# A change to a kernel

A Trainium2 kernel in raw Bass. Each change is traced through the code before it is run; then its result is given, and at the end why.

## The inputs

From the reference program:

~~~python
D_MODEL = 1024
BATCH = 1
SEQ = 512
DEPTH = 1
DEC_BATCH = 8
DEC_SEQ = 4
PAST_LEN = 4096
PAGE_SIZE = 128
GLA_HEADS = 4
GLA_DV = D_MODEL // (2 * GLA_HEADS)
GLA_DK = GLA_DV // 2
GLA_RANK = 16
GLA_TAU = 16.0
GLA_CHUNK = 64
GLA_WIDTH = GLA_HEADS * GLA_DV
NSA_HEADS = 8
NSA_KV_HEADS = 2
NSA_GROUP = NSA_HEADS // NSA_KV_HEADS
NSA_HEAD_DIM = D_MODEL // (2 * NSA_HEADS)
NSA_WIDTH = NSA_HEADS * NSA_HEAD_DIM
CMP_BLK = 32
CMP_STRIDE = 16
CMP_HIDDEN = 2 * NSA_HEAD_DIM
SLC_BLK = 64
SLC_TOP_N = 16
WINDOW = 512
NSA_QBLK = 64
FORCE_BONUS = 1e4
NEG = -1e30
MIX_WIDTH = GLA_WIDTH + NSA_WIDTH
D_FF = -(-8 * D_MODEL // (3 * 256)) * 256
ALPHA = (2 * DEPTH) ** 0.25
BETA = (8 * DEPTH) ** -0.25
KV_W = 2 * NSA_KV_HEADS * NSA_HEAD_DIM
IN_SIZES = (GLA_HEADS * GLA_DK, GLA_HEADS * GLA_DK, GLA_WIDTH, GLA_RANK, GLA_WIDTH,
            NSA_WIDTH, KV_W, KV_W, KV_W, 3 * NSA_HEADS)
IN_WIDTH = sum(IN_SIZES)
IN_SPLITS = tuple(int(v) for v in np.cumsum(IN_SIZES)[:-1])
~~~

The reference program's inputs, by name, type and shape:

~~~text
x_prompt: float32 [1, 512, 1024]
x_sample: float32 [8, 4, 1024]
state_gla: float32 [1, 8, 4, 64, 128]
cache_cmp_kv: float32 [1, 320, 128, 2, 2, 64]
cache_slc_kv: float32 [1, 320, 128, 2, 2, 64]
cache_win_kv: float32 [1, 8, 512, 2, 2, 64]
page_table: int32 [8, 32]
c_prompt: float32 [1, 1024]
c_sample: float32 [8, 1024]
ln_in_g: float32 [1024]
ln_in_b: float32 [1024]
w_ada: float32 [1, 1024, 6144]
b_ada: float32 [1, 6144]
w_in: float32 [1, 1024, 2856]
gla_w_a2: float32 [1, 16, 256]
gla_b_a: float32 [1, 256]
gla_norm_g: float32 [1, 128]
cmp_pe: float32 [1, 32, 2, 64]
cmp_w1: float32 [1, 2, 2048, 128]
cmp_b1: float32 [1, 2, 128]
cmp_w2: float32 [1, 2, 128, 64]
w_o: float32 [1, 1024, 1024]
ln1_g: float32 [1, 1024]
ln1_b: float32 [1, 1024]
w_ffn_in: float32 [1, 1024, 5632]
w_ffn_out: float32 [1, 2816, 1024]
ln2_g: float32 [1, 1024]
ln2_b: float32 [1, 1024]
~~~

## The kernel

This version passes the check below. Parts that the changes do not touch are left out, as marked.

~~~python
from contextlib import ExitStack
import concourse.bass as bass
from concourse import mybir
ALU = mybir.AluOpType
ACT = mybir.ActivationFunctionType
F32 = mybir.dt.float32
I32 = mybir.dt.int32
U32 = mybir.dt.uint32
AX = mybir.AxisListType
P = 128
D = 1024
KD = D // P
LP = 512
TT = LP // P
DB, DS = 8, 4
LS = DB * DS
NT = LP + LS
HALF = NT // 2
NC = 1 + DB
# ... lines 20 to 42 left out
NQ = 32
NG = P // NQ
# ... lines 45 to 57 left out
RING, SLOT = 4, 2 * P * KD
N_ADA1, N_IN, N_ADA3, N_O, N_F1, N_F2 = 8, 12, 4, 4, 22, 16
S_IN = N_ADA1
TURNS = N_IN // RING
S_O = S_IN + 2 * N_IN
S_ADA3 = S_O + N_O
S_F1 = S_ADA3 + N_ADA3
S_F2 = S_F1 + N_F1
def build(nc, a, out):
    (y_t, gla_p, gla_s, cmp_p, cmp_s, slc_p, slc_s, win_p, win_s) = out
    gate_scr = nc.dram_tensor("gate_scr", (LS, R, G, 3), F32, kind="Internal").ap()
    with ExitStack() as ctx:
# ... lines 70 to 72 left out
        def sem(name):
            if name not in sems:
                sems[name] = ctx.enter_context(nc.semaphore(name))
            return sems[name]
# ... lines 77 to 79 left out
        W1 = sb("w1", [P, 2, 2, JP, HID])
        RR = sb("ringreg", [P, RING * SLOT])
        RC = sb("creg", [P, SPAN * KVW])
        RS = sb("sreg", [P, SPAN * KVW + 4 * KVW])
        X = RX[:, :].rearrange("p (k t) -> p k t", k=KD)
        XC = RM[:, :].rearrange("p (k t) -> p k t", k=KD)
        MIXT = XC
        U = RC[:, 0:KD * NT].rearrange("p (k t) -> p k t", k=KD)
        xsum = RC[:, 0:NT]
        SQ = RS[:, 0:KD * NT].rearrange("p (k t) -> p k t", k=KD)
        Z = RZ[:, :].rearrange("p (k t) -> p k t", k=ZT)
        HT = Z
        ring = [RR[:, s * SLOT:(s + 1) * SLOT] for s in range(RING)]
        wslot = [r.rearrange("p (k c) -> p k c", k=KD) for r in ring]
        wslot1 = [r.rearrange("p (k h c) -> p k h c", k=KD, h=2) for r in ring]
        ident = sb("ident", [P, P])
        ones = sb("ones", [P, P])
        pen = sb("pen", [P, P])
        mod = sb("mod", [P, 6, KD, NC])
# ... lines 99 to 104 left out
        rstd = sb("rstd", [P, NT])
# ... lines 106 to 139 left out
        PS = ctx.enter_context(nc.psum_tensor("PS", [P, 8, 512], F32))
        dense = [PS[:, 4 + 2 * b:6 + 2 * b, 0:HALF] for b in range(2)]
        stat = [PS[:, 2 * b:2 * b + 2, 0:HALF] for b in range(2)]
        out_acc = stat + dense
        QW = NT // NG
        rows4 = rstd[:, 0:QW]
        def quarters(t):
            return t.rearrange("p (q t) -> p q t", q=NG)
        def halves(t):
            return t.rearrange("p (h t) -> p h t", h=2)
# ... lines 150 to 201 left out
        KT = RZ[:, 0:SPAN * P]
        KTW = RZ[:, 4096:4096 + WIN]
# ... lines 204 to 224 left out
        QT = KD // 2
        TW = RM[:, :].rearrange("p (n k t) -> p n k t", n=4, k=QT)
        SW = W1[:, :, :, :, :].rearrange("p a b j x -> p (a b j x)").rearrange("p (s n k x) -> p s n k x", s=2, n=4, k=QT)
        SWI = RS[:, 0:2 * 4 * QT * P].rearrange("p (s n k x) -> p s n k x", s=2, n=4, k=QT)
        IB = [[RS[:, 4864 + (4 * s + n) * HALF:4864 + (4 * s + n + 1) * HALF] for n in range(4)] for s in range(2)]
        def pair_banks(n):
            return [2 + 3 * (n % 2) + m for m in range(3)]
        FB = [[RS[:, (9 * s + n) * HALF:(9 * s + n + 1) * HALF] for n in range(5)] for s in range(2)]
        FU, FW = ([RS[:, (9 * s + n) * HALF:(9 * s + n + 2) * HALF] for s in range(2)] for n in (5, 7))
        FT = [RS[:, (18 + 2 * s) * HALF:(20 + 2 * s) * HALF] for s in range(2)]
        ff_banks = ((5, 3, 4), (0, 1, 2))
        NPAIR = ZT // 2
        ISUM = {"u2": 1, "u3": 2, "z22": 3, "z12": 4, "z21": 5}
        FSUM = {"u2": 1, "w1": 2, "u3": 3, "up2": 4, "g2": 5, "up1": 6, "w2": 7}
        def ff_sums(i, k, name):
            return i * 7 * RING + 7 * k + FSUM[name] + 5 * NPAIR
        KH = KF // 2
        LH, WH = KH * HALF, KH * P
# ... lines 243 to 250 left out
        HB = [[HT[:, a * KH:(a + 1) * KH, b * HALF:(b + 1) * HALF] for b in range(2)] for a in range(2)]
        T2 = [x.rearrange("p (k t) -> p k t", k=KH) for x in (RS[:, 22 * HALF:22 * HALF + LH], RM[:, 0:LH])]
        T2 = T2 + [HB[0][1], W1[:, :, :, :, :].rearrange("p a b j x -> p (a b j x)")[:, 0:LH].rearrange("p (k t) -> p k t", k=KH)]
# ... lines 254 to 271 left out
        def matmul(o, lhsT, rhs, start, stop, **kw):
            return nc.tensor.matmul(o, lhsT, rhs, start=start, stop=stop, **kw)
        block = ctx.enter_context(nc.Block())
        @block.sync
        def _(sp):
            for n in range(4):
                sp.dma_start(X[:, 2 * n:2 * n + 2, :], a["x_t"][:, 2 * n:2 * n + 2, :]).then_inc(sem(f"x_in{n}"), 16)
            def stretch(src, base, count, views):
                full = count // RING
                with sp.Fori(0, full) as i:
                    for k in range(RING):
                        sp.wait_ge(sem("weights_used"), i * (2 * RING) + 2 * (base + k - RING + 1))
                        s = (base + k) % RING
                        sp.dma_start(views[s], src[bass.ds(i * RING + k, 1)].rearrange("o p x -> p (o x)")
                                     ).then_inc(sem(f"ring_full{s}"), 16)
                for n in range(base + full * RING, base + count):
                    sp.wait_ge(sem("weights_used"), 2 * (n - RING + 1))
                    sp.dma_start(views[n % RING], src[n - base]).then_inc(sem(f"ring_full{n % RING}"), 16)
            for n in range(RING):
                sp.dma_start(ring[n], a["w_ada"][n]).then_inc(sem(f"ring_full{n}"), 16)
            for n in range(RING, N_ADA1):
                sp.wait_ge(sem("weights_used"), 2 * (n - RING + 1))
                sp.dma_start(ring[n % RING], a["w_ada"][n]).then_inc(sem(f"ring_full{n % RING}"), 16)
# ... lines 295 to 297 left out
                        sp.wait_ge(sem("weights_used"), i * 16 + 2 * (n - RING + 1))
# ... lines 299 to 304 left out
            sp.wait_ge(sem("weights_used"), 2 * (n - RING + 1))
            sp.dma_start(ring[n % RING][:, 0:KD * MISC], a["w_misc"]).then_inc(sem(f"ring_full{n % RING}"), 16)
            sp.wait_ge(sem("weights_used"), 2 * (n - RING + 2))
            sp.dma_start(ring[(n + 1) % RING], a["w_ada"][N_ADA1 + N_IN - 1]).then_inc(sem(f"ring_full{(n + 1) % RING}"), 16)
            sp.wait_ge(sem("weights_used"), 2 * S_O)
# ... lines 310 to 344 left out
            batch(0, False)
            with sp.Fori(1, DB) as b:
# ... lines 347 to 354 stand in the diff
                elif n % RING == 0:
                    sp.wait_ge(sem("weights_used"), 2 * S_F2 + 8 * (n // RING - 1))
# ... lines 357 to 366 left out
        def _(pool):
# ... lines 368 to 421 left out
            nc.gpsimd.memset(rmask[:, LP:NT].rearrange("p (c i) -> p c i", i=DS)[:, :, 0:1], 0.0).then_inc(sem("rmask"), 1)
            us = U[:, :, LP:NT].rearrange("p (a k) (b q) -> p a k b q", a=2, q=DS)
# ... lines 424 to 432 stand in the diff
            pool.wait_ge(sem("ln_var"), 1)
            w = wslot[S_IN % RING].rearrange("p (a k) (h c) -> p a h k c", a=2, h=2)
            pool.wait_ge(sem(f"ring_full{S_IN % RING}"), 16 * (S_IN // RING + 1))
# ... lines 436 to 442 left out
            pool.dma_start(W1[:], a["w1"]).then_inc(sem("w1_in"), 16)
# ... lines 444 to 455 left out
            for lo in range(2):
                rows = slice(lo * DK, (lo + 1) * DK)
# ... lines 458 to 509 left out
            w = wslot1[S_F1 % RING].rearrange("p (a k) h c -> p a h k c", a=2)
            pool.wait_ge(sem(f"ring_full{S_F1 % RING}"), 16 * (S_F1 // RING + 1))
            for n, (o, x, y, op) in enumerate(block_sums([SW[:, 0, m] for m in range(4)], w[:, 0, 0], w[:, 1, 0], w[:, 0, 1], w[:, 1, 1])):
# ... lines 513 to 528 stand in the diff
                        pe.wait_ge(sem(f"x_in{k // 2}"), 16)
                    for h in range(2):
                        last = matmul(stat[0][:, h, :], ones[:, :], X[:, k, h * HALF:(h + 1) * HALF], k == 0, k == KD - 1)
                last.then_inc(sem("ln_mean"), 1)
            def ln_var(nth):
                for k in range(KD):
                    pe.wait_ge(sem("ln_sq"), nth * KD + k + 1)
                    for q in range(NG):
                        last = matmul(PS[q * NQ:(q + 1) * NQ, 2, 0:QW], ones[:, 0:NQ], SQ[:, k, q * QW:(q + 1) * QW], k == 0, k == KD - 1)
                last.then_inc(sem("ln_var"), 1)
            def ln_spread(nth):
# ... lines 540 to 545 stand in the diff
            def slot_ready_in_turn(n, i):
                pe.wait_ge(sem(f"ring_full{n % RING}"), i * 32 + 16 * (n // RING + 1))
            def ada(n, a_, bank, i=0):
                if a_ >= 2 or not isinstance(i, int):
                    pe.wait_ge(sem("ada_row"), i * 4 + a_ - 1)
                for c in range(KD):
                    q = c % NG
                    last = matmul(PS[q * NQ:(q + 1) * NQ, bank + a_ % 2, 0:2 * P], cs[:, c, :], wslot[n % RING][:, c, :],
                                  c < NG, c >= KD - NG)
                last.then_inc(sem("weights_used"), 2)
            def ada_turn(a_, bank):
                k = a_ % 4
                for f in range(2):
                    last = matmul(pmods(bank)[:, 2 * k + f, :], ada_rows[a_ % 2][:, f * P:(f + 1) * P], fold[:, :], True, True)
                last.then_inc(sem("ada_t"), 1)
# ... lines 561 to 577 left out
                    pe.wait_ge(sem("ada_row"), k)
# ... lines 579 to 581 left out
            def product(bank, w, src, start):
                for c in range(QT):
                    last = matmul(PS[:, bank, 0:HALF], w(c), src(c), start and c == 0, c == QT - 1, skip_group_check=not start)
                return last
            def row_turn(a_):
                k = a_ % 4
                pe.wait_ge(sem("ada_row"), a_ + 1)
# ... lines 589 to 593 left out
            def in_pair(n):
                a, b, c = pair_banks(n)
                slot = S_IN + 2 * n
                w = wslot[slot % RING]
                sw = SWI[:, n % 2]
                slot_ready(slot, 0, 0)
                def p2():
                    if n == 0:
                        pe.wait_ge(sem("ln_u"), KD // 2)
                        pe.wait_ge(sem("mod_one"), 3 + KD // 2)
                    pe.wait_ge(sem("blk_copy"), 2 * n + 1)
                    product(a, lambda q: w[:, QT + q, 0:P], lambda q: U[:, QT + q, 0:HALF], False).then_inc(sem("blk_prod"), 1)
# ... lines 606 to 611 left out
                last.then_inc(sem("blk_prod"), 1)
# ... lines 613 to 615 left out
                    pe.wait_ge(sem("blk_s"), 2)
                else:
                    pe.wait_ge(sem("blk_s"), 4 * n + 4)
                if n >= 2:
                    pe.wait_ge(sem("blk_sum"), 5 * (n - 2) + ISUM["z21"])
                product(b, lambda q: sw[:, 1, q, :], lambda q: TW[:, 1, q, :], True).then_inc(sem("blk_prod"), 1)
# ... lines 622 to 624 left out
                    pe.wait_ge(sem("blk_sum"), 5 * (n - 2) + ISUM["z12"])
                product(c, lambda q: sw[:, 0, q, :], lambda q: TW[:, 0, q, :], True).then_inc(sem("blk_prod"), 1)
                if n:
                    p2()
                pe.wait_ge(sem("blk_sum"), 5 * n + ISUM["u2"])
                if n == 0:
                    pe.wait_ge(sem("u_s"), 7)
                    pe.wait_ge(sem("blk_s"), 4)
                product(b, lambda q: sw[:, 2, q, :], lambda q: TW[:, 2, q, :], False).then_inc(sem("blk_prod"), 1)
                pe.wait_ge(sem("blk_copy"), 2 * n + 2)
                if n == 0:
                    pe.wait_ge(sem("u_s"), 8)
                product(c, lambda q: sw[:, 3, q, :], lambda q: U[:, QT + q, HALF:NT], False).then_inc(sem("blk_prod"), 1)
                pe.wait_ge(sem("blk_sum"), 5 * n + ISUM["u3"])
                product(b, lambda q: w[:, QT + q, P:2 * P], lambda q: TW[:, 3, q, :], False).then_inc(sem("weights_used"), 2)
# ... lines 640 to 644 left out
                    pe.wait_ge(sem("blk_sum"), 5 * (NPAIR - 2) + ISUM["z21"])
                    wm = ring[(S_IN + 2 * n) % RING][:, 0:KD * MISC].rearrange("p (k c) -> p k c", k=KD)
                    project(lambda c: wm[:, c, :], 1, U, MISC).then_inc(sem("weights_used"), 2)
# ... lines 648 to 653 left out
                last.then_inc(sem("weights_used"), 2)
            row_turn(N_ADA1 + N_IN - 1)
            pe.wait_ge(sem("dense_free"), NPAIR + 1)
            pe.wait_ge(sem("blk_sum"), 5 * NPAIR)
# ... lines 658 to 973 left out
            with pe.Fori(1, DB - 1) as b:
                batch(b, True, True)
# ... lines 976 to 1015 stand in the diff
                return last
            def ffn_in(i, slots):
                for k in slots:
                    a, b, c = ff_banks[k % 2]
                    w = wslot1[(S_F1 + k) % RING]
                    sw = SW[:, k % 2]
# ... lines 1022 to 1028 stand in the diff
                            last = matmul(PS[:, a, 0:HALF], w[:, q, 0, :], U[:, q, 0:HALF], q == 0, q == QT - 1)
                        last.then_inc(sem("blk_prod"), 1)
                    def p2():
                        if head:
# ... lines 1033 to 1050 stand in the diff
                        pe.wait_ge(sem("blk_s"), 4 * NPAIR + 4)
                    product(b, lambda q: sw[:, 2, q, :], lambda q: TW[:, 2, q, :], False).then_inc(sem("blk_prod"), 1)
                    pe.wait_ge(sem("blk_copy"), 2 * NPAIR + i * 2 * RING + 2 * k + 2)
                    product(c, lambda q: sw[:, 3, q, :], lambda q: U[:, QT + q, HALF:NT], False).then_inc(sem("blk_prod"), 1)
                    pe.wait_ge(sem("blk_sum"), ff_sums(i, k + 2, "u3"))
                    product(b, lambda q: w[:, QT + q, 1, :], lambda q: TW[:, 3, q, :], False).then_inc(sem("weights_used"), 2)
# ... lines 1057 to 1059 left out
                ffn_in(i, range(RING))
            ffn_in(full, range(N_F1 - full * RING))
            def long_product(bank, w, src, start, between=None, at=None):
# ... lines 1063 to 1085 stand in the diff
                def slot(m):
                    pe.wait_ge(*o2_in(n, m))
                def s3():
                    pe.wait_ge(sem("blk_s"), BW2 + 4 if n == 0 else BW2 + 3 + 4 * (n + 1))
                    long_product(d, S2k[3], HB[1][1], True).then_inc(sem("blk_prod"), 1)
# ... lines 1091 to 1095 left out
                    pe.wait_ge(sem("blk_sum"), BS2 + 6 * (n - 1))
                slot(0)
                long_product(a, w[0], HB[0][0], True).then_inc(sem("blk_prod"), 1)
                if n == 0:
                    pe.wait_ge(sem("h_ready"), N_F1)
                def p2(between=None):
                    slot(1)
                    pe.wait_ge(sem("blk_copy"), BC2 + n + 1)
                    long_product(a, w[1], HB[1][0], False, between, 6 if between else None).then_inc(sem("blk_prod"), 1)
                last_pair = n == KD // 2 - 1
# ... lines 1106 to 1117 left out
                if n == 0:
                    pe.wait_ge(sem("blk_s"), BW2 + 6)
                long_product(b, S2k[2], T2[2], False).then_inc(sem("blk_prod"), 1)
# ... lines 1121 to 1138 stand in the diff
            def link(ins):
                step[0] += 1
                ins.then_inc(sem("act_step"), 1)
                act.wait_ge(sem("act_step"), step[0])
            def ln_act(nth):
                for k in range(KD):
                    act.wait_ge(sem("ln_cent"), nth * KD + k + 1)
                    nc.scalar.activation(SQ[:, k, :], XC[:, k, :], ACT.Square).then_inc(sem("ln_sq"), 1)
                act.wait_ge(sem("ln_rec"), nth + 1)
                nc.scalar.activation(rows4, rows4, ACT.Sqrt).then_inc(sem("ln_rstd"), 1)
            def modulated(nth, chunk, tiles):
                for k in tiles:
                    act.wait_ge(sem("ln_h"), nth * KD + k + 1)
                    nc.scalar.activation(U[:, k, 0:LP], X[:, k, 0:LP], ACT.Identity, bias=mod[:, chunk, k, 0:1],
                                         scale=mod[:, chunk + 1, k, 0:1]).then_inc(sem("ln_u"), 1)
            def residual(nth, k):
                nc.scalar.activation(X[:, k, :], X[:, k, :], ACT.Identity, bias=lna[:, 2 * nth + 1, k:k + 1],
                                     scale=lna[:, 2 * nth, k:k + 1]).then_inc(sem("x_alpha"), 1)
# ... lines 1157 to 1163 left out
            for n in range(NPAIR):
                first, _, third = pair_banks(n)
                p1, u2, u3, p5 = IB[n % 2]
# ... lines 1167 to 1189 left out
            for t in range(TT + 1):
# ... lines 1191 to 1193 left out
                bank = 4 - 4 * (t % 2)
# ... lines 1195 to 1282 left out
            def hidden_in(b, c, waited):
# ... lines 1284 to 1286 left out
                nc.scalar.activation(HXS.rearrange("p g (n e) -> p g n e", e=2)[:, :, :, 1], middle(c), ACT.Identity,
                                     bias=cbias[:, c:c + 1]).then_inc(sem("cmp_mid"), 1)
# ... lines 1289 to 1298 left out
            def batch(b, odd, waited, more):
# ... lines 1300 to 1333 left out
                for n in range(9):
                    act.wait_ge(sem("kt_t"), b * 9 + n + 1)
                    dst = KT[:, (n - 1) * 512:n * 512] if n else KTW
# ... lines 1337 to 1345 left out
            with act.Fori(0, DB // 2 - 1) as i:
                batch(i * 2 + 1, 1, True, True)
# ... lines 1348 to 1363 stand in the diff
                    act.wait_ge(sem("blk_sum"), ff_sums(i, k + 2, "g2"))
                    nc.scalar.activation(FT[k % 2][:, HALF:NT], g2, ACT.Tanh, scale=0.5).then_inc(sem("ff_th"), 1)
                    if isinstance(i, int) and i == 0:
# ... lines 1367 to 1373 left out
                gate(i, RING)
            gate(full, N_F1 - full * RING)
# ... lines 1376 to 1400 stand in the diff
            step = [0]
            def link(ins):
                step[0] += 1
                ins.then_inc(sem("dve_step"), 1)
                dve.wait_ge(sem("dve_step"), step[0])
            def ada_row(a_, n, bank, i=0):
                dve.wait_ge(sem("weights_used"), i * 16 + 2 * n + 2)
# ... lines 1408 to 1431 stand in the diff
                nc.vector.scalar_tensor_tensor(out=cth, in0=mod[:, chunk + 1], scalar=1.0, in1=shift, op0=ALU.add, op1=ALU.mult).then_inc(sem("mod_one"), 1)
                nc.vector.scalar_tensor_tensor(out=mod[:, chunk + 1], in0=mod[:, chunk + 1], scalar=1.0, in1=gain, op0=ALU.add, op1=ALU.mult
# ... lines 1434 to 1436 left out
            def mod_copy(i, t, c, bank):
                dve.wait_ge(sem("ada_t"), i * 4 + t)
                nc.vector.tensor_tensor(mod[:, bass.ds(c, 1), :, :].rearrange("p o k c -> p (o k) c"), pmods(bank),
                                        bada[:, bass.ds(c, 1), :].rearrange("p o k -> p (o k)").unsqueeze(2).to_broadcast([P, KD, NC]),
                                        ALU.add).then_inc(sem("mod_free"), 1)
# ... lines 1442 to 1475 left out
            def sums(n, w):
# ... lines 1477 to 1849 left out
            batch(DB - 1, True, False)
            step[0] += SPER * DB
# ... lines 1852 to 1886 stand in the diff
            dve.wait_ge(sem("mod_free"), 7)
            def weight_sums(i, k):
                slot = (S_F1 + k) % RING
# ... lines 1890 to 1894 left out
            def hidden(i, n, more):
                for k in range(n):
                    a, b, c = (PS[:, m, 0:HALF] for m in ff_banks[k % 2])
# ... lines 1898 to 1904 stand in the diff
                    dve.wait_ge(sem("ff_th"), i * 2 * RING + 2 * k + 1)
                    nc.vector.scalar_tensor_tensor(out=gw[:, 0:HALF], in0=th[:, 0:HALF], scalar=1.0, in1=a, op0=ALU.add, op1=ALU.mult
                                                   ).then_inc(sem("blk_sum"), 1)
# ... lines 1908 to 1938 left out
            def residual_half(f, h, part):
                x, ga = X[:, f, :], mod[:, 5, f, :]
                lo, hi = ((0, HALF), (HALF, LP))[h]
                last = nc.vector.scalar_tensor_tensor(out=x[:, lo:hi], in0=part[:, 0:hi - lo], scalar=ga[:, 0:1], in1=x[:, lo:hi],
                                                      op0=ALU.mult, op1=ALU.add)
# ... lines 1944 to 1979 stand in the diff
            for m, (x, y) in ((1, (HB[1][1], T2[0])), (2, (HB[1][1], HB[0][1])), (3, (HB[1][0], T2[1]))):
                nc.vector.tensor_tensor(T2[m], x, y, ALU.subtract).then_inc(sem("blk_s"), 1)
                dve.wait_ge(sem("blk_s"), BW2 + 4 + m)
            for n in range(KD // 2):
                a, b, c, d = (PS[:, m, 0:HALF] for m in o2_banks[n % 2])
                p1 = o2p1[n % 2]
# ... lines 1986 to 1988 left out
                last_pair = n == KD // 2 - 1
# ... lines 1990 to 2004 left out
                if n:
                    dve.wait_ge(sem("blk_prod"), o2_product(n, "s3"))
# ... lines 2007 to 2026 stand in the diff
    import concourse.bacc as bacc
    from concourse import mybir as mb
    from concourse.bass_utils import run_bass_kernel_spmd
    v = {k: np.asarray(x) for k, x in inputs.items()}
    def rows(m):
        return m.reshape(-1, KD, P).transpose(2, 1, 0)
    def tiles(w, per):
# ... lines 2034 to 2079 left out
~~~

## The check

Each version is built for the chip and then run in the instruction-level simulator with its race detector on. The run must end, and the outputs must be finite and agree with the reference within bounds. A version can fail by a data race, a semaphore race, a deadlock, NaN or inf, wrong values, a read of memory that it has not written, or a refusal by the build. The simulator fills memory that was never written with NaN and refuses most reads of bytes that still belong to an earlier tile.

## Change 1, to the kernel above

~~~diff
--- before.py
+++ after.py
@@ -347,8 +347,22 @@
                 batch(b, True)
             sp.wait_ge(sem("seg_t"), 16 * DB)
             stretch(a["w_o"], S_O, N_O, ring)
-            stretch(a["w_ada"][N_ADA1 + N_IN:], S_ADA3, N_ADA3, ring)
-            stretch(a["w_f1"], S_F1, N_F1, ring)
+            def ada_load(k):
+                slot = (S_ADA3 + k) % RING
+                sp.wait_ge(sem("wo_tile"), KD + 2 * (k + 1))
+                sp.dma_start(ring[slot], a["w_ada"][N_ADA1 + N_IN + k]).then_inc(sem(f"ring_full{slot}"), 16)
+            def ffn_load(k):
+                slot = (S_F1 + k) % RING
+                sp.wait_ge(sem("weights_used"), 2 * (S_F1 + k - RING + 1))
+                sp.dma_start(ring[slot], a["w_f1"][k]).then_inc(sem(f"ring_full{slot}"), 16)
+            ada_load(0)
+            ada_load(1)
+            ffn_load(0)
+            ada_load(2)
+            ada_load(3)
+            for k in range(1, RING):
+                ffn_load(k)
+            stretch(a["w_f1"][RING:], S_F1 + RING, N_F1 - RING, ring)
             for n in range(N_F2):
                 if n < RING:
                     sp.wait_ge(sem("weights_used"), 2 * (S_F2 + n - RING + 1))
@@ -424,9 +438,9 @@
             xs = X[:, :, LP:NT].rearrange("p (a k) (b q) -> p a k b q", a=2, q=DS)
             ms = mod[:, :, :, 1:NC].rearrange("p c (a k) b -> p c a k b", a=2)
             shp = [P, QT, DB, DS]
-            def sample_u(nth, chunk, n):
+            def sample_u(turn, chunk, n):
                 for a_ in range(2):
-                    pool.wait_ge(sem("ln_h"), nth * KD + QT * (a_ + 1))
+                    pool.wait_ge(sem("ln_h"), turn * KD + QT * (a_ + 1))
                     nc.gpsimd.tensor_tensor(us[:, a_], xs[:, a_], ms[:, chunk + 1, a_].unsqueeze(3).to_broadcast(shp), ALU.mult).then_inc(sem("u_s"), 1)
                     pool.wait_ge(sem("u_s"), n + 2 * a_ + 1)
                     nc.gpsimd.tensor_tensor(us[:, a_], us[:, a_], ms[:, chunk, a_].unsqueeze(3).to_broadcast(shp), ALU.add).then_inc(sem("u_s"), 1)
@@ -513,16 +527,11 @@
                 nc.gpsimd.tensor_tensor(o, x, y, op).then_inc(sem("u_s"), 1)
                 pool.wait_ge(sem("u_s"), n + 9)
             pool.wait_ge(sem("mod_one"), 7 + KD // 2)
-            sample_u(1, 3, 12)
+            sample_u(2, 3, 12)
             pool.wait_ge(sem("h_ready"), KH)
             nc.gpsimd.tensor_tensor(T2[0], HB[0][1], HB[0][0], ALU.subtract).then_inc(sem("u_s"), 1)
         @block.tensor
         def _(pe):
-            def sum_mean(nth):
-                pe.wait_ge(sem("x_sum"), (KD + 1) if nth == 1 else 3 * KD + 2)
-                for h in range(2):
-                    last = matmul(stat[0][:, h, :], ones[:, :], xsum[:, h * HALF:(h + 1) * HALF], True, True)
-                last.then_inc(sem("ln_mean"), 1)
             def ln_mean():
                 for k in range(KD):
                     if k % 2 == 0:
@@ -540,6 +549,21 @@
                 pe.wait_ge(sem("ln_rstd"), nth + 1)
                 for q in range(NG):
                     last = matmul(PS[:, q, 0:QW], ones[q * NQ:q * NQ + 1, :], rows4[q * NQ:q * NQ + 1, :], True, True)
+                last.then_inc(sem("ln_bc"), 1)
+            def half_mean(h, turn, bank, sums):
+                pe.wait_ge(sem("x_sum"), sums)
+                matmul(PS[:, bank, 0:HALF], ones[:, :], xsum[:, h * HALF:(h + 1) * HALF], True, True).then_inc(sem("ln_mean"), 1)
+            def half_var(h, turn, bank):
+                for k in range(KD):
+                    pe.wait_ge(sem("ln_sq"), turn * KD + k + 1)
+                    for q in (2 * h, 2 * h + 1):
+                        last = matmul(PS[q * NQ:(q + 1) * NQ, bank, 0:QW], ones[:, 0:NQ], SQ[:, k, q * QW:(q + 1) * QW], k == 0, k == KD - 1)
+                last.then_inc(sem("ln_var"), 1)
+            def half_spread(h, turn, banks):
+                pe.wait_ge(sem("ln_rstd"), turn + 1)
+                for j, bank in enumerate(banks):
+                    q = 2 * h + j
+                    last = matmul(PS[:, bank, 0:QW], ones[q * NQ:q * NQ + 1, :], rows4[q * NQ:q * NQ + 1, :], True, True)
                 last.then_inc(sem("ln_bc"), 1)
             def slot_ready(base, i, k):
                 pe.wait_ge(sem(f"ring_full{(base + k) % RING}"), i * 16 + 16 * ((base + k) // RING + 1))
@@ -976,40 +1000,48 @@
             batch(DB - 1, True, False)
             cmp_values(DB - 1)
             pe.wait_ge(sem("sc_ev"), 4 * DB)
-            slot_ready(S_O, 0, 0)
-            for f in range(2):
+            def wo_tile(n, h):
+                bank = (0, 2, 4, 6)[n % 4] if h == 0 else (3, 2, 5)[n % 3]
+                if n % 2 == 0 and h == 0:
+                    slot_ready(S_O, 0, n // 2)
+                if h == 0 and n >= 4:
+                    pe.wait_ge(sem("res_free"), n - 3)
+                if h == 1:
+                    pe.wait_ge(sem("res_free"), KD + n - 2 if n >= 3 else KD - 2)
                 for c in range(KD):
-                    matmul(out_acc[f][:, 0, :], wslot[S_O % RING][:, c, f * P:(f + 1) * P], MIXT[:, c, 0:HALF], c == 0, c == KD - 1)
+                    last = matmul(PS[:, bank, 0:HALF], wslot[(S_O + n // 2) % RING][:, c, n % 2 * P:(n % 2 + 1) * P],
+                                  MIXT[:, c, h * HALF:(h + 1) * HALF], c == 0, c == KD - 1)
+                last.then_inc(sem("wo_tile"), 1)
+            first = N_ADA1 + N_IN
+            def late_ada(k):
+                slot_ready(S_ADA3 + k, 0, 0)
+                ada(S_ADA3 + k, first + k, 6)
+            def late_turn(k):
+                pe.wait_ge(sem("ada_row"), first + k + 1)
+                ada_turn(first + k, 4)
+            pe.sem_inc(sem("weights_used"), 2 * N_O)
+            for n in range(2):
+                wo_tile(n, 0)
             pe.wait_ge(sem("sc_exp"), 3 * DB)
             pe.wait_ge(sem("vc_ev"), DB)
             tail(DB - 1)
+            wo_tile(2, 0)
             pe.wait_ge(sem("o_rows"), DB)
             turn(DB - 1)
+            for n in range(3, KD):
+                wo_tile(n, 0)
             pe.wait_ge(sem("o_ev"), 2 * DB)
-            for k in range(N_O):
-                slot_ready(S_O, 0, k)
-                for f in range(2):
-                    n = 2 * k + f
-                    pe.wait_ge(sem("res_free"), n + 1)
-                    for c in range(KD):
-                        for h in range(0 if k else 1, 2):
-                            last = matmul(out_acc[n % 4][:, h, :], wslot[(S_O + k) % RING][:, c, f * P:(f + 1) * P],
-                                          MIXT[:, c, h * HALF:(h + 1) * HALF], c == 0, c == KD - 1)
-                    last.then_inc(sem("weights_used"), 1)
-            pe.wait_ge(sem("x_res"), KD)
-            sum_mean(1)
-            first = N_ADA1 + N_IN
-            for k in range(5):
-                if k < 4:
-                    slot_ready(S_ADA3 + k, 0, 0)
-                    ada(S_ADA3 + k, first + k, 6)
-                if k == 1:
-                    ln_var(1)
-                if k >= 1:
-                    pe.wait_ge(sem("ada_row"), first + k)
-                    ada_turn(first + k - 1, 4)
-                if k == 2:
-                    ln_spread(1)
+            for n in range(KD):
+                wo_tile(n, 1)
+                if n == 0:
+                    half_mean(0, 1, 0, 1 + KD)
+                if n == 2:
+                    half_var(0, 1, 1)
+                if n == 4:
+                    late_ada(0)
+                    half_spread(0, 1, (0, 1))
+                if n == 6:
+                    late_ada(1)
             def product(bank, w, src, start):
                 for c in range(QT):
                     last = matmul(PS[:, bank, 0:HALF], w(c), src(c), start and c == 0, c == QT - 1, skip_group_check=not start)
@@ -1022,7 +1054,10 @@
                     head = isinstance(i, int) and i == 0 and k == 0
                     slot_ready(S_F1, i, k)
                     def p1():
-                        pe.wait_ge(sem("blk_sum"), ff_sums(i, k, "w1"))
+                        if head:
+                            pe.wait_ge(sem("res_free"), 2 * KD - 2)
+                        else:
+                            pe.wait_ge(sem("blk_sum"), ff_sums(i, k, "w1"))
                         for q in range(QT):
                             if head:
                                 pe.wait_ge(sem("ln_u"), KD // 2 + q + 1)
@@ -1033,18 +1068,33 @@
                             pe.wait_ge(sem("ln_u"), KD // 2 + KD)
                         pe.wait_ge(sem("blk_copy"), 2 * NPAIR + i * 2 * RING + 2 * k + 1)
                         product(a, lambda q: w[:, QT + q, 0, :], lambda q: U[:, QT + q, 0:HALF], False).then_inc(sem("blk_prod"), 1)
+                    def s0():
+                        pe.wait_ge(sem("blk_sum"), ff_sums(i, k, "g2"))
+                        product(c, lambda q: sw[:, 0, q, :], lambda q: TW[:, 0, q, :], True).then_inc(sem("blk_prod"), 1)
+                    def s1():
+                        pe.wait_ge(sem("blk_sum"), ff_sums(i, k, "up1"))
+                        product(b, lambda q: sw[:, 1, q, :], lambda q: TW[:, 1, q, :], True).then_inc(sem("blk_prod"), 1)
                     p1()
                     if head:
+                        half_mean(1, 2, 0, 1 + 2 * KD)
                         p2()
+                        late_turn(0)
+                        late_turn(1)
+                        late_ada(2)
+                        half_var(1, 2, 1)
+                        late_turn(2)
+                        late_ada(3)
+                        half_spread(1, 2, (0, 1))
+                        late_turn(3)
                         pe.wait_ge(sem("u_s"), 12)
+                        pe.wait_ge(sem("blk_s"), 4 * NPAIR + 1)
+                        s0()
                         pe.wait_ge(sem("blk_s"), 4 * NPAIR + 2)
+                        s1()
                     else:
                         pe.wait_ge(sem("blk_s"), 4 * NPAIR + i * 4 * RING + 4 * k + 4)
-                    pe.wait_ge(sem("blk_sum"), ff_sums(i, k, "up1"))
-                    product(b, lambda q: sw[:, 1, q, :], lambda q: TW[:, 1, q, :], True).then_inc(sem("blk_prod"), 1)
-                    pe.wait_ge(sem("blk_sum"), ff_sums(i, k, "g2"))
-                    product(c, lambda q: sw[:, 0, q, :], lambda q: TW[:, 0, q, :], True).then_inc(sem("blk_prod"), 1)
-                    if not head:
+                        s1()
+                        s0()
                         p2()
                     pe.wait_ge(sem("blk_sum"), ff_sums(i, k + 2, "u2"))
                     if head:
@@ -1063,23 +1113,8 @@
                 for q in range(KH):
                     last = matmul(PS[:, bank, 0:HALF], w[:, q, :], src[:, q, :], start and q == 0, q == KH - 1, skip_group_check=not start)
                     if q == at:
-                        between(1)
+                        between()
                 return last
-            def half_mean(h):
-                pe.wait_ge(sem("x_sum"), 3 * KD + 2 - 2 * h)
-                matmul(PS[:, 3 + h, 0:HALF], ones[:, :], xsum[:, h * HALF:(h + 1) * HALF], True, True).then_inc(sem("ln_mean"), 1)
-            def half_var(h):
-                for k in range(KD):
-                    pe.wait_ge(sem("ln_sq"), (3 - h) * KD + k + 1)
-                    for q in (2 * h, 2 * h + 1):
-                        last = matmul(PS[q * NQ:(q + 1) * NQ, 5 + h, 0:QW], ones[:, 0:NQ], SQ[:, k, q * QW:(q + 1) * QW], k == 0, k == KD - 1)
-                last.then_inc(sem("ln_var"), 1)
-            def half_spread(h):
-                pe.wait_ge(sem("ln_rstd"), 4 - h)
-                for j in range(2):
-                    q = 2 * h + j
-                    last = matmul(PS[:, 6 * h + j, 0:QW], ones[q * NQ:q * NQ + 1, :], rows4[q * NQ:q * NQ + 1, :], True, True)
-                last.then_inc(sem("ln_bc"), 1)
             def ffn_out(n):
                 a, b, c, d = o2_banks[n % 2]
                 w = wpairk[n % 2]
@@ -1121,18 +1156,18 @@
                 if n:
                     s3()
                 if last_pair:
-                    p2(half_mean)
+                    p2(lambda: half_mean(1, 3, 4, 4 * KD))
                 pe.wait_ge(sem("blk_sum"), BS2 + 6 * n + (3 if n else 4))
                 if n == 0:
                     pe.wait_ge(sem("blk_s"), BW2 + 7)
                 slot(3)
-                long_product(b, w[3], T2[3], False, half_var if last_pair else None, 5 if last_pair else None).then_inc(sem("weights_used"), 8)
+                long_product(b, w[3], T2[3], False, (lambda: half_var(1, 3, 6)) if last_pair else None, 5 if last_pair else None).then_inc(sem("weights_used"), 8)
             for n in range(KD // 2):
                 ffn_out(n)
-            half_spread(1)
-            half_mean(0)
-            half_var(0)
-            half_spread(0)
+            half_spread(1, 3, (6, 7))
+            half_mean(0, 4, 3, 4 * KD + 2)
+            half_var(0, 4, 5)
+            half_spread(0, 4, (0, 1))
         @block.scalar
         def _(act):
             step = [0]
@@ -1348,16 +1383,31 @@
                 batch(i * 2 + 2, 0, True, True)
             batch(DB - 1, 1, True, False)
             exponentials_of(DB - 1)
-            ln_act(1)
+            def half_squares(h, turn):
+                t = slice(h * HALF, (h + 1) * HALF)
+                for k in range(KD):
+                    act.wait_ge(sem("ln_cent"), turn * KD + k + 1)
+                    nc.scalar.activation(SQ[:, k, t], XC[:, k, t], ACT.Square).then_inc(sem("ln_sq"), 1)
+            def half_root(h, turn):
+                r = rows4[h * 2 * NQ:(h + 1) * 2 * NQ, :]
+                act.wait_ge(sem("ln_rec"), turn + 1)
+                nc.scalar.activation(r, r, ACT.Sqrt).then_inc(sem("ln_rstd"), 1)
             act.wait_ge(sem("mod_one"), 7 + KD // 2)
-            modulated(1, 3, range(KD))
+            for h in range(2):
+                half_squares(h, 1 + h)
+                half_root(h, 1 + h)
+                t = slice(h * HALF, HALF if h == 0 else LP)
+                for k in range(KD):
+                    act.wait_ge(sem("ln_h"), (1 + h) * KD + k + 1)
+                    nc.scalar.activation(U[:, k, t], X[:, k, t], ACT.Identity, bias=mod[:, 3, k, 0:1],
+                                         scale=mod[:, 4, k, 0:1]).then_inc(sem("ln_u"), 1)
             def gate(i, n):
                 for k in range(n):
                     a, b, c = ff_banks[k % 2]
                     p1, u2, u3, p5, g2 = FB[k % 2]
                     act.wait_ge(sem("blk_prod"), 6 * NPAIR + i * 6 * RING + 6 * k + 1)
                     nc.scalar.activation(p1, PS[:, a, 0:HALF], ACT.Copy).then_inc(sem("blk_copy"), 1)
-                    act.wait_ge(sem("blk_prod"), 6 * NPAIR + i * 6 * RING + 6 * k + (4 if isinstance(i, int) and i + k == 0 else 3))
+                    act.wait_ge(sem("blk_prod"), 6 * NPAIR + i * 6 * RING + 6 * k + 3)
                     nc.scalar.activation(p5, PS[:, c, 0:HALF], ACT.Copy).then_inc(sem("blk_copy"), 1)
                     act.wait_ge(sem("blk_prod"), 6 * NPAIR + i * 6 * RING + 6 * k + 4)
                     nc.scalar.activation(FT[k % 2][:, 0:HALF], PS[:, a, 0:HALF], ACT.Tanh, scale=0.5).then_inc(sem("ff_th"), 1)
@@ -1376,25 +1426,16 @@
             for n in range(KD // 2):
                 act.wait_ge(sem("blk_prod"), o2_product(n, "p1"))
                 nc.scalar.activation(o2p1[n % 2], PS[:, o2_banks[n % 2][0], 0:HALF], ACT.Copy).then_inc(sem("blk_copy"), 1)
-            def half_squares(h):
-                t = slice(h * HALF, (h + 1) * HALF)
-                for k in range(KD):
-                    act.wait_ge(sem("ln_cent"), (3 - h) * KD + k + 1)
-                    nc.scalar.activation(SQ[:, k, t], XC[:, k, t], ACT.Square).then_inc(sem("ln_sq"), 1)
-            def half_root(h):
-                r = rows4[h * 2 * NQ:(h + 1) * 2 * NQ, :]
-                act.wait_ge(sem("ln_rec"), 4 - h)
-                nc.scalar.activation(r, r, ACT.Sqrt).then_inc(sem("ln_rstd"), 1)
             def half_out(h):
                 t = slice(h * HALF, (h + 1) * HALF)
                 for k in range(KD):
-                    act.wait_ge(sem("ln_h"), (3 - h) * KD + k + 1)
+                    act.wait_ge(sem("ln_h"), (4 - h) * KD + k + 1)
                     nc.scalar.activation(X[:, k, t], XC[:, k, t], ACT.Identity, bias=lnv[:, 5, k:k + 1], scale=lnv[:, 4, k:k + 1]).then_inc(sem("ln_x"), 1)
-            half_squares(1)
-            half_root(1)
-            half_squares(0)
+            half_squares(1, 3)
+            half_root(1, 3)
+            half_squares(0, 4)
             half_out(1)
-            half_root(0)
+            half_root(0, 4)
             half_out(0)
         @block.vector
         def _(dve):
@@ -1408,24 +1449,23 @@
                 if a_ >= 2 or not isinstance(i, int):
                     dve.wait_ge(sem("ada_t"), i * 4 + a_ - 1)
                 nc.vector.tensor_copy(ada_rows[a_ % 2], PS[:, bank + a_ % 2, 0:2 * P]).then_inc(sem("ada_row"), 1)
-            def ln_dve(nth, between=None):
-                dve.wait_ge(sem("ln_mean"), nth + 1)
+            def half_centre(h, turn, bank):
+                t = slice(h * HALF, (h + 1) * HALF)
+                dve.wait_ge(sem("ln_mean"), turn + 1)
                 for k in range(KD):
-                    nc.vector.tensor_tensor(halves(XC[:, k, :]), halves(X[:, k, :]), stat[0], ALU.subtract).then_inc(sem("ln_cent"), 1)
-                if between:
-                    between(0)
-                    between(1)
-                dve.wait_ge(sem("ln_var"), nth + 1)
-                link(nc.vector.tensor_scalar(rows4, PS[:, 2, 0:QW], 1e-5, float(D) ** -2, ALU.add, ALU.mult))
-                nc.vector.reciprocal(rows4, rows4).then_inc(sem("ln_rec"), 1)
-                if between:
-                    between(2)
-                dve.wait_ge(sem("ln_bc"), nth + 1)
-                for k in range(KD):
-                    nc.vector.tensor_tensor(quarters((X if nth < 2 else XC)[:, k, :]), quarters(XC[:, k, :]), PS[:, 0:NG, 0:QW], ALU.mult
-                                            ).then_inc(sem("ln_h"), 1)
-                    if between and k == 1:
-                        between(3)
+                    nc.vector.tensor_tensor(XC[:, k, t], X[:, k, t], PS[:, bank, 0:HALF], ALU.subtract).then_inc(sem("ln_cent"), 1)
+            def half_rows(h, turn, bank):
+                rows = slice(h * 2 * NQ, (h + 1) * 2 * NQ)
+                dve.wait_ge(sem("ln_var"), turn + 1)
+                link(nc.vector.tensor_scalar(rows4[rows, :], PS[rows, bank, 0:QW], 1e-5, float(D) ** -2, ALU.add, ALU.mult))
+                nc.vector.reciprocal(rows4[rows, :], rows4[rows, :]).then_inc(sem("ln_rec"), 1)
+            def half_scaled(h, turn, banks, dst, tiles=range(KD)):
+                t = slice(h * HALF, (h + 1) * HALF)
+                dve.wait_ge(sem("ln_bc"), turn + 1)
+                bc = PS[:, banks[0]:banks[1] + 1, 0:QW]
+                for k in tiles:
+                    nc.vector.tensor_tensor(dst[:, k, t].rearrange("p (q t) -> p q t", q=2), XC[:, k, t].rearrange("p (q t) -> p q t", q=2), bc,
+                                            ALU.mult).then_inc(sem("ln_h"), 1)
             def fold_gain(nth, chunk, n):
                 shp = [P, KD, NC]
                 gain, shift = (lnv[:, 2 * nth + m, :].unsqueeze(2).to_broadcast(shp) for m in range(2))
@@ -1852,35 +1892,54 @@
             value_rows(DB - 1)
             tail(DB - 1)
             output(DB - 1)
-            dve.sem_inc(sem("res_free"), 4)
             nc.vector.memset(xsum, 0.0).then_inc(sem("x_sum"), 1)
             dve.wait_ge(sem("x_alpha"), KD)
+            def wo_residual(f, h):
+                lo, hi = ((0, HALF), (HALF, LP))[h]
+                x, ga, n = X[:, f, :], mod[:, 2, f, :], h * KD + f
+                acc = PS[:, (3, 2, 5)[f % 3] if h else (0, 2, 4, 6)[f % 4], 0:HALF]
+                dve.wait_ge(sem("wo_tile"), n + 1)
+                last = nc.vector.scalar_tensor_tensor(out=x[:, lo:hi], in0=acc[:, 0:hi - lo], scalar=ga[:, 0:1], in1=x[:, lo:hi],
+                                                      op0=ALU.mult, op1=ALU.add)
+                if h == 0:
+                    last.then_inc(sem("res_free"), 1)
+                else:
+                    t = rstd[:, 2 * QW:2 * QW + LS]
+                    nc.vector.tensor_tensor(t.rearrange("p (b q) -> p b q", q=DS), acc[:, LP - HALF:HALF].rearrange("p (b q) -> p b q", q=DS),
+                                            ga[:, 1:NC].unsqueeze(2).to_broadcast([P, DB, DS]), ALU.mult).then_inc(sem("res_free"), 1)
+                dve.wait_ge(sem("res_free"), n + 1)
+                if h == 1:
+                    nc.vector.tensor_tensor(x[:, LP:NT], x[:, LP:NT], t, ALU.add).then_inc(sem("x_res"), 1)
+                    dve.wait_ge(sem("x_res"), f + 1)
+                part = slice(h * HALF, (h + 1) * HALF)
+                dve.wait_ge(sem("x_sum"), n + 1)
+                nc.vector.tensor_tensor(xsum[:, part], xsum[:, part], x[:, part], ALU.add).then_inc(sem("x_sum"), 1)
+            def late_row(k):
+                ada_row(N_ADA1 + N_IN + k, S_ADA3 + k, 6)
             for f in range(KD):
-                dve.wait_ge(sem("weights_used"), 2 * S_O + f + 1)
-                if f:
-                    dve.wait_ge(sem("x_res"), f)
-                ga = mod[:, 2, f, :]
-                x = X[:, f, :]
-                for lo, hi in ((0, HALF), (HALF, LP)):
-                    nc.vector.scalar_tensor_tensor(out=x[:, lo:hi], in0=out_acc[f % 4][:, lo // HALF, 0:hi - lo], scalar=ga[:, 0:1], in1=x[:, lo:hi],
-                                                   op0=ALU.mult, op1=ALU.add)
-                t = rstd[:, 0:LS].rearrange("p (b q) -> p b q", q=DS)
-                nc.vector.tensor_tensor(t, out_acc[f % 4][:, 1, LP - HALF:HALF].rearrange("p (b q) -> p b q", q=DS),
-                                        ga[:, 1:NC].unsqueeze(2).to_broadcast([P, DB, DS]), ALU.mult).then_inc(sem("res_free"), 1)
-                dve.wait_ge(sem("res_free"), f + 5)
-                nc.vector.tensor_tensor(x[:, LP:NT], x[:, LP:NT], rstd[:, 0:LS], ALU.add).then_inc(sem("x_res"), 1)
-                dve.wait_ge(sem("x_res"), f + 1)
-                dve.wait_ge(sem("x_sum"), f + 1)
-                nc.vector.tensor_tensor(xsum, xsum, x, ALU.add).then_inc(sem("x_sum"), 1)
-            dve.wait_ge(sem("x_res"), KD)
-            ln_dve(1, lambda k: ada_row(N_ADA1 + N_IN + k, S_ADA3 + k, 6))
+                wo_residual(f, 0)
+            for f in range(KD):
+                wo_residual(f, 1)
+                if f == 0:
+                    half_centre(0, 1, 0)
+                if f == 2:
+                    half_rows(0, 1, 1)
+                if f == 4:
+                    half_scaled(0, 1, (0, 1), X)
+                    late_row(0)
+            late_row(1)
+            half_centre(1, 2, 0)
+            late_row(2)
+            half_rows(1, 2, 1)
+            late_row(3)
+            half_scaled(1, 2, (0, 1), X, range(QT))
+            mod_copy(0, N_ADA1 + N_IN + 4, 5, 4)
+            half_scaled(1, 2, (0, 1), X, range(QT, KD))
             dve.sem_inc(sem("blk_sum"), 14)
             ub = U.rearrange("p (a k) (b t) -> p a b k t", a=2, b=2)
             for n, (o, x, y, op) in enumerate(block_differences([TW[:, m] for m in range(4)], ub[:, 0, 0], ub[:, 0, 1], ub[:, 1, 0], ub[:, 1, 1])):
-                if n == 1:
-                    mod_copy(0, N_ADA1 + N_IN + 4, 5, 4)
                 if n < 2:
-                    dve.wait_ge(sem("ln_u"), KD // 2 + QT * (n + 1))
+                    dve.wait_ge(sem("ln_u"), KD // 2 + KD + QT * (n + 1))
                     dve.wait_ge(sem("u_s"), 14 + 2 * n)
                 nc.vector.tensor_tensor(o, x, y, op).then_inc(sem("blk_s"), 1)
                 dve.wait_ge(sem("blk_s"), 4 * NPAIR + n + 1)
@@ -1898,7 +1957,7 @@
                     p1, u2, u3, p5, g2 = FB[k % 2]
                     up, gw, th = FU[k % 2], FW[k % 2], FT[k % 2]
                     dve.wait_ge(sem("blk_copy"), 2 * NPAIR + i * 2 * RING + 2 * k + 1)
-                    dve.wait_ge(sem("blk_prod"), 6 * NPAIR + i * 6 * RING + 6 * k + (3 if isinstance(i, int) and i + k == 0 else 2))
+                    dve.wait_ge(sem("blk_prod"), 6 * NPAIR + i * 6 * RING + 6 * k + (4 if isinstance(i, int) and i + k == 0 else 2))
                     nc.vector.tensor_tensor(u2, p1, b, ALU.add).then_inc(sem("blk_sum"), 1)
                     if more or k + 1 < n:
                         weight_sums(i, k + 1)
@@ -1944,36 +2003,20 @@
                 if h == 0:
                     last.then_inc(sem("res_free"), 1)
                     adds[1] += 1
-                    dve.wait_ge(sem("res_free"), KD + 4 + adds[1])
+                    dve.wait_ge(sem("res_free"), 2 * KD + adds[1])
                 else:
                     t = rstd[:, 0:LS].rearrange("p (b q) -> p b q", q=DS)
                     nc.vector.tensor_tensor(t, part[:, LP - HALF:HALF].rearrange("p (b q) -> p b q", q=DS),
                                             ga[:, 1:NC].unsqueeze(2).to_broadcast([P, DB, DS]), ALU.mult).then_inc(sem("res_free"), 1)
                     adds[1] += 1
                     adds[2] += 1
-                    dve.wait_ge(sem("res_free"), KD + 4 + adds[1])
+                    dve.wait_ge(sem("res_free"), 2 * KD + adds[1])
                     nc.vector.tensor_tensor(x[:, LP:NT], x[:, LP:NT], rstd[:, 0:LS], ALU.add).then_inc(sem("x_res"), 1)
                     dve.wait_ge(sem("x_res"), KD + adds[2])
                 adds[0] += 1
-                dve.wait_ge(sem("x_sum"), KD + 1 + adds[0])
+                dve.wait_ge(sem("x_sum"), 2 * KD + 1 + adds[0])
                 part_of = slice(h * HALF, (h + 1) * HALF)
                 nc.vector.tensor_tensor(xsum[:, part_of], xsum[:, part_of], x[:, part_of], ALU.add).then_inc(sem("x_sum"), 1)
-            def half_centre(h):
-                t = slice(h * HALF, (h + 1) * HALF)
-                dve.wait_ge(sem("ln_mean"), 4 - h)
-                for k in range(KD):
-                    nc.vector.tensor_tensor(XC[:, k, t], X[:, k, t], PS[:, 3 + h, 0:HALF], ALU.subtract).then_inc(sem("ln_cent"), 1)
-            def half_rows(h):
-                rows = slice(h * 2 * NQ, (h + 1) * 2 * NQ)
-                dve.wait_ge(sem("ln_var"), 4 - h)
-                link(nc.vector.tensor_scalar(rows4[rows, :], PS[rows, 5 + h, 0:QW], 1e-5, float(D) ** -2, ALU.add, ALU.mult))
-                nc.vector.reciprocal(rows4[rows, :], rows4[rows, :]).then_inc(sem("ln_rec"), 1)
-            def half_scaled(h):
-                t = slice(h * HALF, (h + 1) * HALF)
-                dve.wait_ge(sem("ln_bc"), 4 - h)
-                for k in range(KD):
-                    x = XC[:, k, t].rearrange("p (q t) -> p q t", q=2)
-                    nc.vector.tensor_tensor(x, x, PS[:, 6 * h:6 * h + 2, 0:QW], ALU.mult).then_inc(sem("ln_h"), 1)
             adds = [0, 0, 0]
             pair_sums(0)
             dve.wait_ge(sem("u_s"), 17)
@@ -2007,20 +2050,20 @@
                     partial(5, o2t12, o2t12, d)
                     residual_half(2 * n, 1, o2t12)
                 if last_pair:
-                    half_centre(1)
+                    half_centre(1, 3, 4)
                     dve.wait_ge(sem("blk_prod"), o2_product(n, "p2"))
                     residual_half(2 * n, 0, a)
-                    half_rows(1)
+                    half_rows(1, 3, 6)
                 else:
                     pair_sums(n + 1)
                 t21 = o2u2 if last_pair else o2t21
                 dve.wait_ge(sem("weights_used"), 2 * S_F2 + 8 * (n + 1))
                 partial(6, t21, p1, b)
                 residual_half(2 * n + 1, 0, t21)
-            half_centre(0)
-            half_scaled(1)
-            half_rows(0)
-            half_scaled(0)
+            half_centre(0, 4, 3)
+            half_scaled(1, 3, (6, 7), XC)
+            half_rows(0, 4, 5)
+            half_scaled(0, 4, (0, 1), XC)
 _OUTS = [(P, KD, NT), (GH, DK, DV), (DB, GH, DK, DV), (LP, KVW), (LS, KVW), (LP, KVW), (LS, KVW), (LP, KVW), (DB, WIN, KVW)]
 def kernel(**inputs):
     import numpy as np
~~~

### Trace

1. The diff in order, without judgement.
- SP: `stretch` for `w_ada` and `w_f1` becomes `ada_load`/`ffn_load`, gated by `wo_tile` and `weights_used`.
- Pool: `sample_u(2, 3, 12)`, so its `ln_h` threshold moves by KD.
- PE: `sum_mean` goes; `half_mean/half_var/half_spread` take a turn number and banks.
- PE: `wo_tile` splits the output projection by token half. Banks are 0,2,4,6 for h=0 and 3,2,5 for h=1. LN half 0 and `late_ada(0..1)` are interleaved.
- PE `ffn_in` head: `half_mean(1,2,0)`, `p2()`, then the late turns and `late_ada(2..3)` interleaved with `half_var(1,2,1)` and `half_spread(1,2,(0,1))`; then s0 before s1.
- PE end and `ffn_out`: renumbered turns 3 and 4.
- ACT: `ln_act(1)`/`modulated(1,..)` become a loop over h; one `gate` threshold changes; the tail is renumbered.
- DVE: `ln_dve` becomes `half_centre/half_rows/half_scaled`; `wo_residual`, `late_row`, the `res_free`/`x_sum` counts and the head's `blk_prod` 3→4 change.

2. SP ring. Do the loads overwrite weights still being read? `ada_load(k)` waits for `wo_tile` at 8+2(k+1). That is the end of `wo_tile(2k+1, 1)`, the last reader of slot (S_O+k)%4, the same slot as S_ADA3+k. `ffn_load(k)` waits for 2*(S_ADA3+k+1), reached by `late_ada(k)` because `pe.sem_inc(sem("weights_used"), 2 * N_O)` supplies the eight for W_O. `ada_load(2)`, queued behind `ffn_load(0)`, needs `late_ada(0)`, issued after `wo_tile(4,1)`; that tile needs only W_O slots. Closed.

3. Output projection banks and counts.
- `wo_tile(4,0)` reuses bank 0 with `res_free`≥1.
- `wo_tile(1,1)` takes bank 2 with `res_free`≥6, so h=0 tile 5 is evacuated.
- `wo_tile(3,1)` takes bank 3 with ≥9, after residual (0,1). Tile (7,1) takes bank 2 with ≥13, after residual (4,1).
- `late_ada(0)` takes bank 6 (20 is even). Tile (4,1) has waited for 10, above the 8 needed for the last h=0 eviction.

The banks of `tail` and `turn` stand in left-out lines, so the early use of banks 4 and 6 cannot be checked here.

4. Aliases: `MIXT = XC`, and `xsum` is U's first tile. Does centring half 0 overwrite inputs of h=1 tiles? `half_centre(0,1,0)` writes columns 0:272 after `wo_residual(0,1)` has seen `wo_tile`≥9, hence every h=0 tile is done. The h=1 tiles read columns 272:544. ACT's U writes for half 0 cover only `xsum[:, 0:272]`, already consumed by `half_mean(0,1,..)`. No overlap.

5. LN half 0 chain:
- PE `half_mean` at n=0 needs `x_sum`≥9: the memset plus eight adds.
- DVE centres at f=0 and raises `ln_cent` to 9..16.
- ACT squares; PE `half_var` at n=2 raises `ln_var` to 2.
- DVE `half_rows` at f=2 raises `ln_rec` to 2; ACT root raises `ln_rstd` to 2.
- PE spread at n=4; DVE `half_scaled` at f=4; ACT writes U and takes `ln_u` to 4+8=12.

Each link is issued ahead of its consumer on its own queue. This part advances.

6. LN half 1, by queue. ACT's order is the loop `for h in range(2)`, then `gate`. In trip h=1:
- `half_squares(1, 2)` needs `ln_cent` 17..24.
- `half_root(1, 2)` needs `ln_rec`≥3.
- The U writes need `ln_h` 17..24.

Only afterwards does `gate(0, RING)` issue the copy of p1 that raises `blk_copy` to 2*NPAIR+1.

PE's order in the head is `p1()`, `half_mean(1, 2, 0, 1 + 2 * KD)`, `p2()`, `late_turn(0)`, `late_turn(1)`, `late_ada(2)`, `half_var(1, 2, 1)`.

Question: can `p2()` be passed before `half_var`? Its printed lines for i=0, k=0 are `pe.wait_ge(sem("ln_u"), KD // 2 + KD)`, that is 12, met by half 0, and `pe.wait_ge(sem("blk_copy"), 2 * NPAIR + i * 2 * RING + 2 * k + 1)`, that is 2*NPAIR+1.

7. Can anything else provide that increment? The input projection's waits run from 2n+1 to 2n+2, ending at 2*NPAIR for n=NPAIR-1. The next increment by count is the head's `nc.scalar.activation(p1, PS[:, a, 0:HALF], ACT.Copy).then_inc(sem("blk_copy"), 1)`. An earlier surplus would let `p2` accumulate onto bank 5 before p1 was copied, defeating that wait in the passing code. So PE stands at `p2` until ACT enters `gate`.

8. Can ACT reach `gate` without PE? `half_root(1, 2)` waits for `ln_rec`≥3. The count is one from the first LN and one from `half_rows(0,1,1)`; the third comes only from `half_rows(1, 2, 1)`. That opens with `dve.wait_ge(sem("ln_var"), turn + 1)`, that is 3, whose only source is PE's `half_var(1, 2, 1)`, queued behind `p2`.

DVE stops even earlier: after `half_centre(1, 2, 0)`, `late_row(2)` waits for `weights_used` ≥ 2*(S_ADA3+2)+2, raised by `late_ada(2)`, also behind `p2`.

The cycle is PE `p2` → ACT `gate` copy → ACT `half_root(1,2)` → DVE `half_rows(1,2)` → PE `half_var(1,2)` behind `p2`. Could PE pull a later matmul past the wait? The Trainium skill's TensorE page says that matmuls stay in program order and only weight loads are pulled ahead. The cycle stands on every schedule. In the replaced code ACT's `modulated` needed nothing that PE issued after `p2`.

9. Remaining places.
- The head swap agrees: s0 is product 3 (ACT copies c at 3), s1 is product 4 (DVE reads b at 4).
- `x_sum` after W_O is 17, the old total plus eight, and the FFN thresholds rise by eight. `res_free` starts the FFN at 16, and waits use `2 * KD + adds[1]`.
- The final turns 3 and 4 match their counts of `ln_mean`, `ln_var` and `ln_bc`.
- `ln_dve` is gone; whether the first LN called it stands in left-out lines.

10. Weighing: the only fault established is the circular wait at the first FFN weight slot, met whatever the timing. The possible bank contact in step 3 rests on unseen lines. The forecast is a run that stops with PE at `p2`'s `blk_copy` wait, ACT at `ln_rec` and DVE at `weights_used`.

Verdict before the run: it deadlocks (chance of passing: 3 in 100).

### Result

The version deadlocked.

~~~text
DeadlockException: Deadlock detected!
simulate(): machine quiescent with 54 timeline(s) still parked — deadlock:
  core 0 I-260: parked on SemWait { wait: SyncWait { sync_type: semaphore, id: 108, ant_name: Some("weights_used"), wait_mode: sem_ge_imm, wait_value: Some(78), wait_reg: None }, receive_overhead_ns: 0 }
  core 0 I-3795: parked on SemWait { wait: SyncWait { sync_type: semaphore, id: 170, ant_name: Some("blk_copy"), wait_mode: sem_ge_imm, wait_value: Some(23), wait_reg: None }, receive_overhead_ns: 29 }
  core 0 I-6007: parked on SemWait { wait: SyncWait { sync_type: semaphore, id: 232, ant_name: Some("ln_rec"), wait_mode: sem_ge_imm, wait_value: Some(3), wait_reg: None }, receive_overhead_ns: 8 }
[cut]
~~~

## Trying a fix

Steps 6 to 8 hold: `p2()` waits for `blk_copy` 23, ACT waits for `ln_rec` 3, and `weights_used` 78 is `late_row(2)`'s count. The repair must place `p2()` after `late_turn(3)`, because `mod_copy` needs that turn before the last four `ln_h` increments.

~~~diff
--- before.py
+++ after.py
@@ -1078,5 +1078,4 @@
                     if head:
                         half_mean(1, 2, 0, 1 + 2 * KD)
-                        p2()
                         late_turn(0)
                         late_turn(1)
@@ -1087,4 +1086,5 @@
                         half_spread(1, 2, (0, 1))
                         late_turn(3)
+                        p2()
                         pe.wait_ge(sem("u_s"), 12)
                         pe.wait_ge(sem("blk_s"), 4 * NPAIR + 1)
~~~

PE now issues every statistic and turn that DVE and ACT need before it waits for the p1 copy, so ACT can reach `gate`. Product order stays p1, p2, s0, s1, and no printed matmul in between touches bank 5, so the partial sum survives. The remaining risk is a second fault hidden by the stop, such as a race on a bank or an alias in left-out lines; the printed counts agree, so a pass is likely. Chance of passing: 84 in 100.

The patched version passed the check.

The run confirms that the reordered head ends and agrees with the reference; it was not run on a chip. The move cures the circular wait and keeps the halves. It gives up `p2()` as work between half 1's mean and variance. The try's "must" holds only while ACT and DVE keep their order: moving ACT's p1 copy ahead of its trip h=1 would also break the cycle. The 78 is `late_row(2)`'s count, but `ffn_load(2)` waits for it too; the message names no engine.

## Why change 1 failed

The rule comes from the code: queues issued in order, whose waits form a cycle, stop whatever the timing. Before the change `ln_var(1)`, `ln_spread(1)` and every late turn stood ahead of `ffn_in` on PE, so no statistic of this normalisation was queued behind the head's `p2()`; only those of the last one were. The Trainium skill's page on debugging hangs lists unsatisfiable waits as a cause of hangs, so a chip would hang too (not run).

The trace in hindsight. The forecast was right, for the right cause. Steps 6 to 8 decided it, and they hold. Step 8's stop of DVE at `late_row(2)` recounts, but SP's `ffn_load(2)` waits for the same value and was not named. Step 6's `gate(0, RING)` rests on left-out lines; `gate(i, RING)` and `gate(full, N_F1 - full * RING)` are printed. Step 7's earlier `blk_copy` increments are inferred from the waits, and the parked value agrees. The possible contact on banks 4 and 6 in step 3, and the removed `ln_dve` in step 9, stand unchanged in the patched version, which passed, so neither fails the check.

To carry over. When work is split or moved so that it is issued behind a wait, here half a normalisation behind a consumer's product, list each engine's queue in order. Follow what that wait needs, together with every wait queued ahead of the needed instruction on its own engine, and check that the chain never comes back to an instruction issued behind the first wait.
